# A change to a kernel

A Trainium2 kernel in Tile. Each change is traced through the code before it is run; then its result is given, and at the end why.

## The inputs

From the reference program:

~~~python
D_MODEL = 1024
BATCH = 1
SEQ = 512
DEPTH = 2
GRID_W = 64
CTX_LEN = 256
N_EVEN = (DEPTH + 1) // 2
N_ODD = DEPTH // 2
MLA_HEADS = 8
QK_NOPE_DIM = 64
QK_ROPE_DIM = 32
QK_HEAD_DIM = QK_NOPE_DIM + QK_ROPE_DIM
V_HEAD_DIM = 64
Q_LORA_RANK = 384
KV_LORA_RANK = 256
QK_SCALE = QK_HEAD_DIM ** -0.5
ROPE_BASE = 10000.0
BLOCK_Q = 128
CONV_GROUPS = 8
CONV_GROUP_DIM = 64
CONV_DIM = CONV_GROUPS * CONV_GROUP_DIM
CONV_WIDTH = 3
CONV_OFFSET = Q_LORA_RANK + KV_LORA_RANK + QK_ROPE_DIM
IN_PROJ_DIM = CONV_OFFSET + 3 * CONV_DIM
MIX_OUT_DIM = MLA_HEADS * V_HEAD_DIM + CONV_DIM
FOURIER_GROUPS = 4
FOURIER_GROUP_DIM = D_MODEL // FOURIER_GROUPS
D_FF = ((8 * D_MODEL + 3 * 256 - 1) // (3 * 256)) * 256
EPS = 1e-6
kernel_name = "hybrid_mla_shortconv_fnet_dit_block"
_drawn_inputs = setup_inputs
def setup_inputs(seed: int = 0) -> dict:
    key = jax.random.key(seed)
    ks = jax.random.split(key, 24)
    nrm = jax.random.normal
    f32 = jnp.float32
    D = D_MODEL
    return {
        "x": nrm(ks[0], (BATCH, SEQ, D), f32),
        "c": nrm(ks[1], (BATCH, D), f32),
        "ctx": nrm(ks[2], (BATCH, CTX_LEN, D), f32),
        "c_ctx": nrm(ks[3], (D,), f32),
        "ada_w": nrm(ks[4], (DEPTH, D, 6 * D), f32) * D ** -0.5,
        "ada_b": nrm(ks[5], (DEPTH, 6 * D), f32) * 0.01,
        "norm1_g": 1.0 + 0.02 * nrm(ks[6], (DEPTH, D), f32),
        "norm2_g": 1.0 + 0.02 * nrm(ks[7], (DEPTH, D), f32),
        "w_in": nrm(ks[8], (N_EVEN, D, IN_PROJ_DIM), f32) * D ** -0.5,
        "q_norm_g": 1.0 + 0.02 * nrm(ks[9], (N_EVEN, Q_LORA_RANK), f32),
        "kv_norm_g": 1.0 + 0.02 * nrm(ks[10], (N_EVEN, KV_LORA_RANK), f32),
        "w_uq": nrm(ks[11], (N_EVEN, Q_LORA_RANK, MLA_HEADS * QK_HEAD_DIM), f32) * Q_LORA_RANK ** -0.5,
        "w_ukv": nrm(ks[12], (N_EVEN, KV_LORA_RANK, MLA_HEADS * (QK_NOPE_DIM + V_HEAD_DIM)), f32) * KV_LORA_RANK ** -0.5,
        "q_gain": 1.0 + 0.02 * nrm(ks[13], (N_EVEN, QK_HEAD_DIM), f32),
        "k_gain": 1.0 + 0.02 * nrm(ks[14], (N_EVEN, QK_HEAD_DIM), f32),
        "conv_w": nrm(ks[15], (N_EVEN, CONV_WIDTH, CONV_DIM), f32) * CONV_WIDTH ** -0.5,
        "w_o": nrm(ks[16], (N_EVEN, MIX_OUT_DIM, D), f32) * MIX_OUT_DIM ** -0.5,
        "w_fourier": nrm(ks[17], (N_ODD, D, D), f32) * D ** -0.5,
        "ffn_w1": nrm(ks[18], (DEPTH, D, D_FF), f32) * D ** -0.5,
        "ffn_w3": nrm(ks[19], (DEPTH, D, D_FF), f32) * D ** -0.5,
        "ffn_w2": nrm(ks[20], (DEPTH, D_FF, D), f32) * D_FF ** -0.5,
    }
def setup_inputs(seed=0):
    import zlib
    import numpy as np
    out = dict(_drawn_inputs(seed))
    spreads = {}
    factors = {'ctx': 5.537,
     'norm2_g': 3.807,
     'q_norm_g': 8.0,
     'kv_norm_g': 8.0,
     'q_gain': 8.0,
     'k_gain': 8.0}
    for name, (base, spread) in spreads.items():
        noise = np.random.default_rng([zlib.crc32(name.encode()), seed]).standard_normal(out[name].shape)
        drawn = base * np.exp(spread * noise) if base else spread * noise
        out[name] = __import__('jax').numpy.asarray(drawn.astype(out[name].dtype))
    for name, factor in factors.items():
        out[name] = (out[name] * factor).astype(out[name].dtype)
    return out
~~~

## The kernel

This version passes the check below. Parts that the changes do not touch are left out, as marked.

~~~python
from contextlib import ExitStack
import numpy as np
import concourse.bass as bass
import concourse.tile as tile
from concourse import bass_utils, mybir
from concourse._compat import with_exitstack
F32 = mybir.dt.float32
F32R = mybir.dt.float32r
BF16 = mybir.dt.bfloat16
I32 = mybir.dt.int32
AF = mybir.ActivationFunctionType
ALU = mybir.AluOpType
AX = mybir.AxisListType
P = 128
D = 1024
KT = 8
T = 512
L = 256
H = 8
NOPE = 64
ROPE = 32
HD = 96
QL = 384
KVL = 256
DFF = 2816
FT = DFF // P
HFT = FT // 2
EPS = 1e-6
QK_SCALE = HD ** -0.5
C_N1, C_N2, C_AB, C_QN, C_KVN, C_CW, C_QK, C_MASK = 0, 16, 32, 128, 131, 133, 145, 147
NCOL = 148
RAW = 6
RING = 5
NPE = 1
WARM = 4
WARM2 = 10
WARM3 = 3
WARM4 = 8
CTX_DOTS = 2
ORDER = (1, 2, 3, 4, 0, 5, 6, 7)
A0 = 1
WO_DOTS = 3
FUP = 11
FUP2 = 4
WF_AHEAD = 5
class Ordered:
    def __init__(self, tc, eng):
        self.tc, self.eng, self.on = tc, eng, False
    def __getattr__(self, name):
        fn = getattr(self.eng, name)
        def call(*args, **kw):
            ins = fn(*args, **kw)
            return self.tc.keep_in_program_order(ins) if self.on else ins
        return call
class Core:
    def __init__(self, tc):
        self.tensor, self.vector, self.scalar = (Ordered(tc, e) for e in (tc.nc.tensor, tc.nc.vector, tc.nc.scalar))
        self.gpsimd, self.sync = tc.nc.gpsimd, tc.nc.sync
    def ordered(self, on, *names):
        for nm in names:
            getattr(self, nm).on = on
@with_exitstack
def backbone(ctx: ExitStack, tc: tile.TileContext, a, out):
    nc = Core(tc)
    PSUM = bass.MemoryType.PSUM
    def pool(name, bufs=1, side="left"):
        return tc.alloc_tile_pool(name=name, bufs=bufs, side=side, reuse_waits="tile")
    const = ctx.enter_context(tc.tile_pool(name="const", bufs=1))
    rawp = ctx.enter_context(tc.tile_pool(name="rawp", bufs=RAW))
    ps = {}
    def psum(name):
        if ps:
            ps["pool"].release()
        ps["pool"] = tc.alloc_tile_pool(name=name, bufs=1, space=PSUM, reuse_waits="tile")
    def ps2(name):
        return ps["pool"].tile([P, 2, 512], F32, tag="s2", name=name, bufs=3)
    def ps1(name):
        return ps["pool"].tile([P, 512], F32, tag="b", name=name, bufs=2)
    psum("ps_a")
    def load(src, name):
        t = rawp.tile([P, src.shape[1]], F32, tag="raw", name=name)
        nc.sync.dma_start(out=t, in_=src)
        return t
    def f(ap):
        return ap.bitcast(F32)
    def split(hi, lo, src):
        nc.scalar.copy(hi, src)
        nc.vector.tensor_sub(lo, src, f(hi))
    def mm3(o, l, r, start, stop):
        nc.tensor.matmul(o, l[0], r[0], start=start, stop=False)
        nc.tensor.matmul(o, l[0], r[1], start=False, stop=False)
        nc.tensor.matmul(o, l[1], r[0], start=False, stop=stop)
    def wsplit(wpool, src, name, r_=None):
        if r_ is None:
            r_ = load(src, name)
        n = r_.shape[1]
        hi = wpool.tile([P, n], F32R, tag="whi", name=name + "h")
        lo = wpool.tile([P, n], F32R, tag="wlo", name=name + "l")
        split(hi, lo, r_)
        return hi, lo
    def step(it, n=1):
        for _ in range(n):
            next(it, None)
    ccs = const.tile([P, KT, 2], F32, name="ccs")
    nc.sync.dma_start(out=ccs, in_=a["cc"])
    ident = const.tile([P, P], F32, name="ident")
    nc.sync.dma_start(out=ident, in_=a["ident"])
    cols = const.tile([P, NCOL], F32, name="cols")
    ones = const.tile([P, P], F32, name="ones")
    nc.vector.memset(ones, 1.0)
    nc.scalar.activation(ccs, ccs, AF.Silu)
    pe_id = const.tile([64, ROPE], F32, name="pe_id")
    def col(base, n=1):
        return cols[:, base:base + n]
    x = const.tile([P, KT, T], F32, name="x")
    csil = const.tile([P, D], F32, name="csil")
    junk = const.tile([P, D], BF16, name="junk")
    mod = const.tile([P, 2, 48], F32, name="mod")
    cmod = const.tile([P, 16], F32, name="cmod")
    amod = const.tile([P, 2, 2, KT], F32, name="amod")
    camod = const.tile([P, KT], F32, name="camod")
    def silu_rows(which):
        o = ps2(f"cb{which}")
        for i in range(KT):
            one = ccs[:, i, which:which + 1]
            nc.tensor.matmul(o[:, i // 4, (i % 4) * P:(i % 4 + 1) * P], one.broadcast_to([P, P]), ident, start=True, stop=True)
        return o
    def dot(dst, w, vec):
        tc.keep_in_program_order(
            nc.vector.scalar_tensor_tensor(junk, w, 1.0, vec, op0=ALU.mult, op1=ALU.mult, accum_out=dst))
    def dot_pool(dst, w, vec):
        for s in (slice(0, 512), slice(512, 1024)):
            tc.keep_in_program_order(nc.gpsimd.tensor_mul(w[:, s], w[:, s], vec[:, s]))
            yield
        tc.keep_in_program_order(nc.gpsimd.tensor_add(w[:, 0:512], w[:, 0:512], w[:, 512:1024]))
        yield
        tc.keep_in_program_order(nc.scalar.activation(junk[:, 0:512], w[:, 0:512], AF.Identity, accum_out=dst))
    def scale_cols(dst, sc, gain):
        nc.vector.scalar_tensor_tensor(dst, sc, 1.0, gain, op0=ALU.add, op1=ALU.mult)
    def ada_chunk(l, chunk, by_pool=False):
        m = chunk * 8
        for i in range(8):
            w = load(a["ada"][l, m + i], f"ada{l}_{m + i}")
            if by_pool:
                yield from dot_pool(mod[:, l, m + i:m + i + 1], w, csil)
            else:
                dot(mod[:, l, m + i:m + i + 1], w, csil)
                yield
        nc.vector.tensor_add(mod[:, l, m:m + 8], mod[:, l, m:m + 8], col(C_AB + 48 * l + m, 8))
        if chunk in (1, 4):
            which = 0 if chunk == 1 else 1
            scale_cols(amod[:, l, which, :], mod[:, l, m:m + 8], col((C_N1, C_N2)[which] + 8 * l, 8))
    def small(name, n):
        t = const.tile([P, 32], F32, tag="small", name=name, bufs=6)
        return t[:, :n]
    def rsqrt(dst, v, n, name):
        s = const.tile([P, 64], F32, tag="rs_s", name=name + "s", bufs=2)
        t = const.tile([P, 64], F32, tag="rs_t", name=name + "t", bufs=2)
        s, t = s[:, :n], t[:, :n]
        nc.scalar.activation(s, v, AF.Sqrt)
        nc.vector.reciprocal(s, s)
        nc.vector.scalar_tensor_tensor(t, s, -0.5, s, op0=ALU.mult, op1=ALU.mult)
        nc.vector.tensor_mul(t, t, v)
        nc.vector.scalar_tensor_tensor(dst, t, 1.5, s, op0=ALU.add, op1=ALU.mult)
    def rsqrt_dve(dst, v, n, name):
        y = const.tile([P, 64], F32, tag="rs_s", name=name + "s", bufs=2)[:, :n]
        t = const.tile([P, 64], F32, tag="rs_t", name=name + "t", bufs=2)[:, :n]
        nc.vector.tensor_scalar(y.bitcast(I32), v.bitcast(I32), 1, None, op0=ALU.arith_shift_right)
        nc.vector.tensor_scalar(y.bitcast(I32), y.bitcast(I32), -1.0, float(0x5F3759DF), op0=ALU.mult, op1=ALU.add)
        for j in range(3):
            nc.vector.scalar_tensor_tensor(t, y, -0.5, y, op0=ALU.mult, op1=ALU.mult)
            nc.vector.tensor_mul(t, t, v)
            nc.vector.scalar_tensor_tensor(dst if j == 2 else y, t, 1.5, y, op0=ALU.add, op1=ALU.mult)
    class Sums:
        def __init__(self, wp, n, name, bufs=2, chains=1):
            self.wp, self.name, self.seen, self.i, self.bufs = wp, name, set(), 0, bufs
            self.accs = [wp.tile([P, n], F32, tag="nacc", name=f"{name}acc{i}", bufs=2) for i in range(chains)]
        def add(self, src, t0, t1, last=False):
            chain = self.i % len(self.accs)
            self.i += 1
            a_ = self.accs[chain][:, t0:t1]
            if (chain, t0) in self.seen:
                sq = self.wp.tile([P, t1 - t0], F32, tag="nsq", name=f"{self.name}sq{self.i}", bufs=self.bufs)
                nc.scalar.activation(sq, src, AF.Square)
                if last:
                    self.accs.append(sq)
                else:
                    nc.vector.tensor_add(a_, a_, sq)
            else:
                nc.scalar.activation(a_, src, AF.Square)
                self.seen |= {(chain, t0), (chain, (t0 + t1) // 2)}
        def mean(self, t0, t1, width, dst):
            nt = (t1 - t0) // P
            st = ps1(f"{self.name}st{t0}")
            for t in range(nt):
                s = slice(t0 + t * P, t0 + (t + 1) * P)
                for acc in self.accs:
                    nc.tensor.matmul(st[:, t:t + 1], acc[:, s], ones[:, 0:1], start=acc is self.accs[0], stop=acc is self.accs[-1])
            nc.vector.tensor_scalar(dst, st[:, :nt], 1.0 / width, EPS, op0=ALU.mult, op1=ALU.add)
        def rstd(self, t0, t1, fill=lambda: None, rr=None):
            nt = (t1 - t0) // P
# ... lines 202 to 205 left out
            if rr is None:
                rr = self.wp.tile([P, nt, P], F32, tag="nt", name=f"{self.name}rr{t0}", bufs=2)
# ... lines 208 to 210 left out
            for t in range(nt):
                nc.tensor.transpose(rb[:, t * P:(t + 1) * P], rr[:, t, :], ident)
            return rb[:, 0:t1 - t0]
    def norm_apply(wp, src, rb, A, sh, hi, lo, t0, t1, name):
        def low(k, t):
            nc.vector.scalar_tensor_tensor(lo[:, k, t0:t1], t, sh[:, k:k + 1], f(hi[:, k, t0:t1]), op0=ALU.add, op1=ALU.subtract)
        late = []
        for k in range(KT):
            t = wp.tile([P, t1 - t0], F32, tag="nt", name=f"{name}t{k}", bufs=2)
            nc.vector.scalar_tensor_tensor(t, src[:, k, t0:t1], A[:, k:k + 1], rb, op0=ALU.mult, op1=ALU.mult)
            nc.scalar.activation(hi[:, k, t0:t1], t, AF.Identity, bias=sh[:, k:k + 1])
            if late:
                low(*late.pop())
            late.append((k, t))
        low(*late.pop())
    mixp = pool("mixp")
    mix = mixp.tile([P, KT, T], F32, name="mix")
# ... lines 228 to 230 left out
    h_hi = p1.tile([P, KT, T], F32R, name="h_hi")
    h_lo = p1.tile([P, KT, T], F32R, name="h_lo")
    early = pool("early", side="right")
    xn = early.tile([P, KT, T], F32, name="xn")
    def warm(n):
        o = ps1("warm")
        for i in range(n):
            nc.tensor.matmul(o[:, 0:P], ones, ones, start=True, stop=True)
    nc.ordered(True, "vector", "scalar", "tensor")
    for kk in range(4):
        nc.sync.dma_start(out=x[:, 2 * kk:2 * kk + 2, :], in_=a["xT"][:, 2 * kk:2 * kk + 2, :])
    ccsil = p1.tile([P, D], F32, name="ccsil")
    warm(WARM)
# ... lines 244 to 251 left out
    def pair_cols(m_, k):
        return m_[:, 0:16].rearrange("p (two k) -> p two k", two=2)[:, :, k]
    def mod_load(k):
        if k < NPE:
            rows[k] = [load(a["adap"][k, hh], f"adap{k}_{hh}") for hh in range(2)]
        else:
            rows[k] = [load(a["ada"][0, base + k], f"ada0_{base + k}") for base in (0, 8)]
        rows[k].append(load(a["wqkv"][k], f"wqkv{k}"))
    mod_ps = {}
    def mod_pe(k):
        o = ps1(f"mp{k}")
        for j in range(2):
            for i in range(8):
                nc.tensor.matmul(o[:, 2 * j:2 * j + 2], rows[k][j][:, i * P:(i + 1) * P], ccs[:, i, :], start=(i == 0), stop=(i == 7))
                yield
        mod_ps[k] = o[:, 0:4].rearrange("p (s v) -> p s v", v=2)
    def mod_dot(k, i):
        m = k + 8 * i
        dot(mod0[:, m:m + 1], rows[k][i], csil)
    def mod_finish(k):
        b_ = pair_cols(cols[:, C_AB:C_AB + 16], k)
        if k < NPE:
            nc.vector.tensor_add(pair_cols(cmod, k), mod_ps[k][:, :, 1], b_)
            mk = mod_ps[k][:, :, 0]
        else:
            mk = pair_cols(mod0, k)
        nc.vector.scalar_tensor_tensor(amod0[:, k:k + 1], mk[:, 1:2], bias1[:, k:k + 1], col(C_N1 + k), op0=ALU.add, op1=ALU.mult)
        nc.vector.tensor_add(mod0[:, k:k + 1], mk[:, 0:1], b_[:, 0:1])
    qw = {}
    def qkv_split(k):
        r_ = rows[k][2]
        wh = wr.tile([P, 704], F32R, tag="whi", name=f"wqkvh{k}")
        wl = wr.tile([P, 640], F32R, tag="wlo", name=f"wqkvl{k}")
        nc.scalar.copy(wh[:, 0:672], r_)
        nc.vector.tensor_sub(wl, r_[:, 0:640], f(wh[:, 0:640]))
        nc.vector.tensor_sub(wh[:, 672:704], r_[:, 640:672], f(wh[:, 640:672]))
        qw[k] = wh, wl
    def hi_lo_affine(hk, lk, src, scale, bias, n, name):
        t = p1.tile([P, n], F32, tag="nt", name=name, bufs=2)
        nc.scalar.activation(t, src, AF.Identity, scale=scale, bias=bias)
        nc.scalar.activation(hk, src, AF.Identity, scale=scale, bias=bias)
        return lambda: nc.vector.tensor_sub(lk, t, f(hk))
    order = ORDER
    sums = Sums(early, T, "nx", 4, 2)
    mod_load(order[0])
    nc.sync.dma_start(out=cols, in_=a["cols"])
    nc.sync.dma_start(out=pe_id, in_=a["pe_id"])
    for k in range(KT):
        sums.add(x[:, k, :], 0, T)
# ... lines 301 to 304 left out
    bias1 = p1.tile([P, KT], F32, name="bias1")
# ... lines 306 to 308 left out
    def xnk(k):
        nc.vector.tensor_mul(xn[:, k, :], x[:, k, :], rb)
    mod_dot(order[0], 1)
    nc.vector.tensor_scalar_add(bias1, col(C_AB + 8, KT), 1.0)
    xnk(order[0])
    mod_finish(order[0])
# ... lines 315 to 319 left out
    for n, k in enumerate(order):
# ... lines 321 to 347 left out
        for i in range(2):
            nc.tensor.matmul(ppe, wh[:, 640:704], r[i], start=(n == 0 and i == 0), stop=(n == 7 and i == 1))
    nc.ordered(False, "vector", "scalar", "tensor")
    cq_hi = pk.tile([P, 3, T], F32R, name="cq_hi")
    cq_lo = pk.tile([P, 3, T], F32R, name="cq_lo")
    cl_hi = pk.tile([P, 2, T], F32R, name="cl_hi")
    cl_lo = pk.tile([P, 2, T], F32R, name="cl_lo")
    cc_hi = pk.tile([P, 2, L], F32R, name="cc_hi")
    cc_lo = pk.tile([P, 2, L], F32R, name="cc_lo")
    pe_f = pk.tile([64, T + L], F32, name="pe_f")
    eps_q = pk.tile([P, 4], F32, name="eps_q")
    mkv = pk.tile([P, 6], F32, name="mkv")
    rkv = pk.tile([P, 6], F32, name="rkv")
    def gain_split(src, g, hi, lo):
        nc.scalar.activation(hi, src, AF.Identity, scale=g)
        nc.vector.scalar_tensor_tensor(lo, src, g, f(hi), op0=ALU.mult, op1=ALU.subtract)
    srcs = [(f"wc{ct}_{w}", a["wconv"][ct, w]) for ct in range(3) for w in range(3)]
    srcs += [(f"wkvc{c}", a["wkvc"][c]) for c in range(3)]
# ... lines 366 to 368 left out
    def fetch(n=1):
        for _ in range(n):
            if len(stream) < len(srcs):
                nm, src = srcs[len(stream)]
                stream.append(wsplit(wr, src, nm))
    def weight():
        taken.append(stream[len(taken)])
        return taken[-1]
    fetch(2)
    sq_q, sq_kv = Sums(p1, T, "sq"), None
    for i in range(3):
        gain_split(pq[i], col(C_QN + i), cq_hi[:, i, :], cq_lo[:, i, :])
        sq_q.add(pq[i], 0, T)
    sq_q.mean(0, T, QL, eps_q)
    nc.vector.tensor_scalar_mul(eps_q, eps_q, EPS)
    sq_kv = Sums(p1, T, "skv")
    for i in range(2):
        gain_split(pkv[i], col(C_KVN + i), cl_hi[:, i, :], cl_lo[:, i, :])
        sq_kv.add(pkv[i], 0, T)
    sq_kv.mean(0, T, KVL, mkv[:, 0:4])
# ... lines 389 to 392 left out
    def conv(ct, side_work):
        def one(which, o):
            w = weight()
            for k in range(KT):
                s = slice(k * P, (k + 1) * P)
                mm3(o, (w[0][:, s], w[1][:, s]), (h_hi[:, k, :], h_lo[:, k, :]), k == 0, k == 7)
            fetch()
            side_work()
# ... lines 401 to 404 left out
        cs = p1.tile([P, T], F32, tag="nsq", name=f"cs{ct}", bufs=2)
        nc.scalar.copy(cs, ocu[:, 0, :])
        one(2, ocu[:, 1, :])
        z = cv.tile([P, T + 2], F32, tag="z", name=f"z{ct}", bufs=1)
# ... lines 409 to 411 left out
        y = p1.tile([P, T], F32, tag="nt", name=f"y{ct}", bufs=2)
        w0 = C_CW + 3 * ct
        nc.scalar.activation(y, z[:, 0:T], AF.Identity, scale=col(w0))
        nc.vector.scalar_tensor_tensor(y, z[:, 1:T + 1], col(w0 + 1), y, op0=ALU.mult, op1=ALU.add)
        nc.vector.scalar_tensor_tensor(y, z[:, 2:T + 2], col(w0 + 2), y, op0=ALU.mult, op1=ALU.add)
        nc.vector.tensor_mul(mix[:, ct, :], ob, y)
    ctxT = ctxp.tile([P, KT, L], F32, name="ctxT")
    hc_hi = ctxp.tile([P, KT, L], F32R, name="hc_hi")
    hc_lo = ctxp.tile([P, KT, L], F32R, name="hc_lo")
    nc.sync.dma_start(out=ctxT, in_=a["ctxT"])
    s_ = Sums(p1, L, "nc")
    for k in range(KT):
        s_.add(ctxT[:, k, :], 0, L)
    def ctx_work():
        for k in range(NPE, KT):
            for base in (0, 8):
                w = load(a["ada"][0, base + k], f"adac{base + k}")
                dot(cmod[:, base + k:base + k + 1], w, ccsil)
                yield
            nc.vector.tensor_add(pair_cols(cmod, k), pair_cols(cmod, k), pair_cols(cols[:, C_AB:C_AB + 16], k))
        scale_cols(camod, cmod[:, 8:16], col(C_N1, 8))
        rc = s_.rstd(0, L)
        yield
        norm_apply(p1, ctxT, rc, camod, cmod, hc_hi, hc_lo, 0, L, "nc")
        yield
# ... lines 437 to 452 left out
    for m in range(2):
        gain_split(ckv[m], col(C_KVN + m), cc_hi[:, m, :], cc_lo[:, m, :])
        sc_.add(ckv[m], 0, L)
    nc.gpsimd.memset(pe_f[32:64, T:T + L], 0.0)
# ... lines 457 to 465 left out
    vv_last = last.tile([P, 6, P], F32R, name="vv_last")
    tok = pool("tok", side="right")
    q_tok = tok.tile([P, H, 4, HD], F32, name="q_tok")
    k_tok = tok.tile([P, H, 6, HD], F32, name="k_tok")
    hp = pool("heads", side="right")
    lived = pool("lived", side="right")
    vv = lived.tile([P, 6, H, P], F32R, name="vv")
    qsc = lived.tile([P, 4, H], F32, name="qsc")
    rope_t = lived.tile([P, 2, 4, ROPE], F32, name="rope_t")
    nc.sync.dma_start(out=rope_t, in_=a["rope"])
    grep = lived.tile([P, 4, ROPE], F32, name="grep")
    nc.sync.dma_start(out=grep, in_=a["grep"])
    gtab = lived.tile([P, 4, 4, ROPE], F32, name="gtab")
    for i in range(4):
        g_b = grep[:, i:i + 1, :].broadcast_to([P, 4, ROPE])
        nc.gpsimd.tensor_mul(gtab[:, i, :, :], rope_t[:, i % 2, :, :], g_b)
    def swap(ap):
        v = ap.rearrange("p n (b h e) -> p n b h e", b=2, h=2)
        return v[:, :, :, 0, :], v[:, :, :, 1, :]
    ssq = lived.tile([P, 4, H], F32, name="ssq")
    rq = lived.tile([P, 4, H], F32, name="rq")
    def uq_tile(t, uq, eng):
# ... lines 488 to 494 left out
        sq = pk.tile([P, 768], F32, tag="qsq", name=f"qsq{t}", bufs=2)
# ... lines 496 to 498 left out
        nc.vector.reduce_sum(ssq[:, t, :], sq.rearrange("p (h d) -> p h d", h=H), axis=AX.X)
        nc.vector.tensor_scalar(ssq[:, t, :], ssq[:, t, :], 1.0 / HD, eps_q[:, t:t + 1], op0=ALU.mult, op1=ALU.add)
        qr = q_tok[:, :, t, NOPE:HD]
        xq = pk.tile([P, H, ROPE], F32, tag="xq", name=f"xq{t}", bufs=1)
# ... lines 503 to 508 left out
    def q_scale(t0, t1, how):
        r_, v, q_ = (w[:, t0:t1, :].rearrange("p t h -> p (t h)") for w in (rq, ssq, qsc))
        how(r_, v, (t1 - t0) * H, f"rq{t0}")
        nc.vector.tensor_scalar_mul(q_, r_, QK_SCALE)
    kpe = lived.tile([P, 6, ROPE], F32, name="kpe")
    kr = lived.tile([P, 6, ROPE], F32, name="kr")
    kpe_ss = lived.tile([P, 6], F32, name="kpe_ss")
    ksc = lived.tile([P, 6, H], F32, name="ksc")
    rk = lived.tile([P, 6, H], F32, name="rk")
    rkk = lived.tile([P, 6, H], F32, name="rkk")
    def kpe_work():
        kpe_ps = ps1("kpe_ps")
        for t in range(6):
            nc.tensor.matmul(kpe_ps[:, t * ROPE:(t + 1) * ROPE], pe_f[:, t * P:(t + 1) * P], pe_id, start=True, stop=True)
        nc.scalar.copy(kpe, kpe_ps[:, 0:6 * ROPE].rearrange("p (t r) -> p t r", t=6))
        nc.vector.tensor_mul(kr, kpe, kpe)
        nc.vector.reduce_sum(kpe_ss, kr, axis=AX.X)
        kr2 = pk.tile([P, H, ROPE], F32, tag="xq", name="kr2", bufs=1)[:, 0:4, :]
# ... lines 527 to 532 left out
    def ukv_work():
        ukv = [weight() for k in range(2)]
        for t in range(6):
# ... lines 536 to 542 left out
            for par in range(2):
# ... lines 544 to 546 left out
                nc.scalar.activation(hi, vs, AF.Identity, scale=r_)
                nc.vector.scalar_tensor_tensor(lo, vs, r_, f(hi), op0=ALU.mult, op1=ALU.subtract)
            nc.scalar.copy(k_tok[:, :, t, 0:NOPE], o[:, 0, :].rearrange("p (h d) -> p h d", h=H))
            sq = pk.tile([P, 512], F32, tag="qsq", name=f"ksq{t}", bufs=2)
            nc.scalar.activation(sq, o[:, 0, :], AF.Square, scale=r_)
            nc.vector.reduce_sum(ksc[:, t, :], sq.rearrange("p (h d) -> p h d", h=H), axis=AX.X)
            nc.vector.tensor_scalar(ksc[:, t, :], ksc[:, t, :], kpe_ss[:, t:t + 1], 1.0 / HD, op0=ALU.add, op1=ALU.mult)
    def k_scale():
        kf = ksc.rearrange("p t h -> p (t h)")
        nc.vector.tensor_scalar(kf, kf, EPS, None, op0=ALU.add)
        rsqrt(rk.rearrange("p t h -> p (t h)"), kf, 6 * H, "rk")
        nc.vector.tensor_mul(rkk, rk, rkv.rearrange("p (t o) -> p t o", o=1).broadcast_to([P, 6, H]))
    def scale_k(h, eng):
        kh = k_tok[:, h]
        eng.tensor_mul(kh[:, :, NOPE:HD], kr, rk[:, :, h:h + 1].broadcast_to([P, 6, ROPE]))
        eng.tensor_mul(kh[:, :, 0:NOPE], kh[:, :, 0:NOPE], rkk[:, :, h:h + 1].broadcast_to([P, 6, NOPE]))
    def scale_q(h, eng, t0=0, t1=4):
        qh = q_tok[:, h, t0:t1]
        eng.tensor_mul(qh, qh, qsc[:, t0:t1, h:h + 1].broadcast_to([P, t1 - t0, HD]))
    def residual(m, o, g_, t0=0, t1=T):
        nc.vector.scalar_tensor_tensor(x[:, m, t0:t1], o, g_, x[:, m, t0:t1], op0=ALU.mult, op1=ALU.add)
    heads, pts, probs, outs = {}, {}, {}, {}
    pin = tc.keep_in_program_order
    PARTS = {"q": (0, 4), "qa": (0, 2), "qb": (2, 4), "k0": (0, 3), "k1": (3, 6)}
    def prep(h, nm, bank):
# ... lines 572 to 574 left out
        if key not in heads:
            n = T if q else 768
            heads[key] = (hp.tile([HD, n], F32R, tag=nm[0] + "Th", name=f"{nm}Th{h}", bufs=2),
                          hp.tile([HD, n], F32R, tag=nm[0] + "Tl", name=f"{nm}Tl{h}", bufs=2))
# ... lines 579 to 585 left out
        pin(nc.scalar.activation(hi[:, d], o, AF.Identity, scale=g_))
        return lambda: pin(nc.vector.scalar_tensor_tensor(lo[:, d], o, g_, f(hi[:, d]), op0=ALU.mult, op1=ALU.subtract))
    kpe_work()
    ukv_work()
# ... lines 590 to 609 left out
    s_ps = [ps["pool"].tile([P, 1024], F32, name=f"s_ps{i}") for i in range(2)][::-1]
    t_ps = [ps["pool"].tile([P, 512], F32, name=f"t_ps{i}") for i in range(2)]
    h_ps, pv_ps = (ps["pool"].tile([P, 512], F32, name=nm) for nm in ("h_ps", "pv_ps"))
    def scores(i):
        h, t = divmod(i, 4)
        (qh, ql), (kh, kl) = heads[h, "q"], heads[h, "k"]
        s = slice(t * P, (t + 1) * P)
        o = s_ps[i % 2]
        for c0, n in ((0, 512), (512, 256)):
            d = slice(c0, c0 + n)
            pin(nc.tensor.matmul(o[:, d], qh[:, s], kh[:, d], start=True, stop=False))
            pin(nc.tensor.matmul(o[:, d], qh[:, s], kl[:, d], start=False, stop=False))
            pin(nc.tensor.matmul(o[:, d], ql[:, s], kh[:, d], start=False, stop=True))
    def top(i):
        m = pp_.tile([P, 2], F32, tag="m", name=f"m{i}", bufs=5)
        pin(nc.vector.reduce_max(m[:, 0:1], s_ps[i % 2][:, 0:768], axis=AX.X, negate=True))
        probs[i] = m
    def soft(i):
        m = probs[i]
        p_ = pp_.tile([P, 768], F32, tag="p", name=f"p{i}", bufs=3)
        pin(nc.scalar.activation(p_, s_ps[i % 2][:, 0:768], AF.Exp, bias=m[:, 0:1], accum_out=m[:, 1:2]))
        probs[i] = m, p_
    def normalise(i):
        m, p_ = probs[i]
        pin(nc.vector.reciprocal(m[:, 1:2], m[:, 1:2]))
        pin(nc.gpsimd.tensor_scalar(p_, p_, m[:, 1:2], 1.0, op0=ALU.mult, op1=ALU.mult))
        probs[i] = p_
    def transp(i, half):
        h, t = divmod(i, 4)
        if t == 0 and half == 0:
            pts[h] = (ap_.tile([P, 6, T], F32R, tag="pth", name=f"pth{h}", bufs=2),
                      ap_.tile([P, 6, T], F32R, tag="ptl", name=f"ptl{h}", bufs=2))
# ... lines 642 to 647 left out
        pin(nc.scalar.copy(hi, ov))
        return lambda: pin(nc.vector.tensor_sub(lo, ov, f(hi)))
    def values(h, c0, c1):
        ph, pl = pts[h]
        if c0 == 0:
            outs[h] = pv_ps
        o = outs[h]
        for c in range(c0, c1):
            v = vv_last[:, c, :] if h == H - 1 else vv[:, c, h, :]
            pin(nc.tensor.matmul(o, v, ph[:, c, :], start=(c == 0), stop=False))
            pin(nc.tensor.matmul(o, v, pl[:, c, :], start=False, stop=(c == 5)))
    def head_out(h):
        o = outs.pop(h)
        pair, r0 = h // 2, 64 * (h % 2)
        main, part = slice(r0, r0 + 64), slice(64 - r0, 128 - r0)
        av = mix[:, 4 + pair, :]
        pin(nc.scalar.copy(av[main], o[part]))
        pin(nc.vector.tensor_add(av[main], o[main], av[main]))
    NI = 4 * H
# ... lines 667 to 691 left out
    def ada2():
        yield from ada_chunk(0, 3, True)
        yield
        yield from ada_chunk(0, 4)
# ... lines 696 to 721 left out
    end_hl = [convh.tile([P, 2, T], F32R, name=f"end_{nm}") for nm in ("hi", "lo")]
    mix_hl = [ap_.tile([P, 6, T], F32R, tag=tag, name=f"mix_{tag}", bufs=2) for tag in ("pth", "ptl")]
    mixs = []
    def mix_split(k):
        hi, lo = (w[:, k, :] for w in mix_hl) if k < 6 else (w[:, k - 6, :] for w in end_hl)
        split(hi, lo, mix[:, k, :])
        mixs.append((hi, lo))
    def last_tile(i):
        for fn in [transp(i, half) for half in range(2)]:
            fn()
# ... lines 732 to 737 left out
    last_tile(NI - 2)
    ring = pool("ring", RING, side="right")
    last_tile(NI - 1)
    wo = [wsplit(ring, a["wo"][m], f"wo{m}") for m in range(4)]
    o_ps = s_ps[0].rearrange("p (two n) -> p two n", two=2)
    def bank(o, i, t0, t1):
        if t1 - t0 == T:
            return o[:, i, :]
        return o[t0 // (t1 - t0)][:, 0, i * (t1 - t0):(i + 1) * (t1 - t0)]
    def out_proj(o, w, i, k0, k1, t0=0, t1=T):
        for k in range(k0, k1):
            s = slice(k * P, (k + 1) * P)
            mm3(bank(o, i, t0, t1), (w[0][:, s], w[1][:, s]), [v[:, t0:t1] for v in mixs[k]], k == 0, k == 7)
# ... lines 751 to 756 left out
    def normed(name, l, which, sums=None):
        hi = main.tile([P, KT, T], F32R, tag="hh", name=name + "hi")
        lo = main.tile([P, KT, T], F32R, tag="hl", name=name + "lo")
        sums = sums or Sums(main, T, name)
        def finish(t0, t1, rb_=None):
            if rb_ is None:
                rb_ = sums.rstd(t0, t1)
            norm_apply(main, x, rb_, amod[:, l, which, :], mod[:, l, 24 * which:24 * which + 8], hi, lo, t0, t1, f"{name}{t0}")
        return hi, lo, sums, finish
    HALVES = ((0, T // 2), (T // 2, T))
    nf = normed("nf0", 0, 1)
    for k in range(4, KT):
        mix_split(k)
    for mp in range(KT // 2):
        o = o_ps if not mp else ps2(f"o{mp}") if mp < 3 else [ps2(f"o{mp}_{half}") for half in range(2)]
        if mp in (1, 2):
            wo += [wsplit(ring, a["wo"][2 * mp + 2 + i], f"wo{2 * mp + 2 + i}") for i in range(2)]
        step(m2, WO_DOTS if mp < 3 else 100)
        for t0, t1 in (HALVES if mp == 3 else [(0, T)]):
# ... lines 776 to 788 left out
    def gated(l, half):
        return [gfn.tile([P, HFT, T], F32R, tag=nm, name=f"{nm}{l}_{half}") for nm in ("gh", "gl")]
    def ffn_w(l, half, j, nm):
        return wsplit(ring, a[nm][l, half * HFT + j], f"{nm}{l}_{half}_{j}")
    def gate(sl, up_, g_, j):
        if up_ is not None:
            nc.vector.tensor_mul(sl, up_, sl)
        split(g_[0][:, j, :], g_[1][:, j, :], sl)
    def ffn(l, nf_, after, filler, nfill, first=None):
        hh, hl = nf_[0], nf_[1]
        it = filler
        for half in range(2):
            gh, gl = first[0] if first and half == 0 else gated(l, half)
            def up(fts, halves, ws=None):
# ... lines 803 to 812 left out
                for j in fts:
                    sl = gfn.tile([P, T], F32, tag="sl", name=f"sl{l}_{half}_{j}", bufs=2)
# ... lines 815 to 827 left out
            for mp in range(KT // 2):
                last = half == 1 and mp == KT // 2 - 1 and not nxt
                o = [ps2(f"f2{l}_{half}_{mp}_{i}") for i in range(2)] if last else ps2(f"f2{l}_{half}_{mp}")
                ws = [[wsplit(ring, a["w2"][l, half, 2 * mp + i][:, c0 * P:c1 * P], f"w2{l}_{half}_{2 * mp + i}_{c0}")
                       for c0, c1 in ((0, 6), (6, 11))] for i in range(2)]
                for t0, t1 in (HALVES if last else [(0, T)]):
                    for i in range(2):
                        m = 2 * mp + i
                        for k in range(HFT):
                            w, s = ws[i][k // 6], slice((k % 6) * P, (k % 6 + 1) * P)
                            mm3(bank(o, i, t0, t1), (w[0][:, s], w[1][:, s]), (gh[:, k, t0:t1], gl[:, k, t0:t1]), k == 0, k == HFT - 1)
                    for i in range(2):
                        m = 2 * mp + i
                        residual(m, bank(o, i, t0, t1), mod[:, l, 40 + m:41 + m], t0, t1)
                        if half == 1:
                            if nxt:
                                nxt(m)
                            else:
                                nc.sync.dma_start(out=out[:, m, t0:t1], in_=x[:, m, t0:t1])
                step(it, nfill)
        step(it, 1000)
    def fill0():
        yield from ada_chunk(0, 5)
        for chunk in range(6):
            yield from ada_chunk(1, chunk)
    g1, sh1 = amod[:, 1, 0, :], mod[:, 1, 0:8]
    gained = {}
    def gain_x():
        sums = Sums(main, T, "nm1")
        hi = main.tile([P, KT, T], F32R, tag="hh", name="nm1hi")
        lo = main.tile([P, KT, T], F32R, tag="hl", name="nm1lo")
        gained.update(sums=sums, hi=hi, lo=lo)
        def block(m):
            sums.add(x[:, m, :], 0, T)
            gain_split(x[:, m, :], g1[:, m:m + 1], hi[:, m, :], lo[:, m, :])
        return block
    ffn(0, nf, gain_x, fill0(), 3)
    fo = pool("fourier", side="right")
    dft = [w.rearrange("p (j c) -> p j c", j=2) for w in wsplit(ring, a["dft"], "dft")]
    ct_ = [w.rearrange("p (j c) -> p j c", j=4) for w in wsplit(ring, a["ctab"], "ctab")]
    st_ = [w.rearrange("p (j c) -> p j c", j=4) for w in wsplit(ring, a["stab"], "stab")]
    v1h = gfn.tile([P, 4, 4, 256], F32R, tag="gh", name="v1h")
    v1l = gfn.tile([P, 4, 4, 256], F32R, tag="gl", name="v1l")
    pairs = fo.tile([P, KT + 2, 2], F32, name="pairs")
    nc.gpsimd.memset(pairs, 0.0)
    nc.vector.tensor_scalar_mul(pairs[:, 0:KT, 0], sh1, float(np.sqrt(T)))
    nc.vector.tensor_add(pairs[:, KT:KT + 2, 0], f(dft[0][:, :, 128]), f(dft[1][:, :, 128]))
    pairs_h = fo.tile([P, KT + 2, 2], F32R, name="pairs_h")
    pairs_l = fo.tile([P, KT + 2, 2], F32R, name="pairs_l")
    split(pairs_h, pairs_l, pairs)
    def first(o, t, gs):
        s = slice(t * P, (t + 1) * P)
        for g in gs:
            for j in range(2):
                mm3(o[:, g // 2, (g % 2) * 256:(g % 2) * 256 + 256], [gained[nm][:, 2 * g + j, s] for nm in ("hi", "lo")],
                    (dft[0][:, j, :], dft[1][:, j, :]), j == 0, j == 1)
    v1_ps = [ps2(f"v1_{t}") for t in range(2)]
    for t in range(2):
        first(v1_ps[t], t, range(3))
    rtok = fo.tile([P, 4], F32, name="rtok")
    gained["sums"].mean(0, T, D, rtok)
    rsqrt(rtok, rtok, 4, "rtok")
    for t in range(4):
        if t < 2:
            first(v1_ps[t], t, (3,))
            o = v1_ps[t]
        else:
            o = ps2(f"v1_{t}")
            first(o, t, range(4))
        ov = o.rearrange("p two n -> p (two n)")
        gain_split(ov, rtok[:, t:t + 1], v1h[:, t].rearrange("p g c -> p (g c)"), v1l[:, t].rearrange("p g c -> p (g c)"))
    z_hl = [main.tile([P, 9 * 258 + 1024], F32R, tag=tag, name=f"z_{tag}") for tag in ("hh", "hl")]
    zh_, zl_ = (w[:, 0:9 * 258].rearrange("p (j n) -> p j n", j=9) for w in z_hl)
    extra = [w[:, 9 * 258:] for w in z_hl]
    zs = []
    for j in range(9):
        if j % 2 == 0:
            o2 = ps2(f"z{j}")
        rows = 4 if j == 8 else P
        zo = o2[0:rows, j % 2, 0:258]
        tab = st_ if 4 <= j < 8 else ct_
        for t in range(4):
            if j == 8:
                w = (v1h[:, t, :, 128], v1l[:, t, :, 128])
            else:
                c0 = 0 if j < 4 else 128
                w = (v1h[:, t, j % 4, c0:c0 + 128], v1l[:, t, j % 4, c0:c0 + 128])
            mm3(zo, w, (tab[0][:, t, :], tab[1][:, t, :]), t == 0, t == 3 and tab is st_)
        for i in range(0 if tab is st_ else 2):
            if j < 4:
                w = [w[:, i, 0:128] for w in dft], [w[:, 2 * j + i, :] for w in (pairs_h, pairs_l)]
            else:
                w = [w[:, i:KT:2, 0] for w in (pairs_h, pairs_l)], [w[:, KT + i, :] for w in (pairs_h, pairs_l)]
            mm3(zo[:, 0:2], *w, False, i == 1)
        zh, zl = zh_[0:rows, j, :], zl_[0:rows, j, :]
        split(zh, zl, zo)
        zs.append((zh, zl))
    wn = rawp.tile([4, D], F32, tag="raw", name="wn")
    nc.sync.dma_start(out=wn, in_=a["wnyq"])
    wnh = fo.tile([4, D], F32R, name="wnh")
    wnl = fo.tile([4, D], F32R, name="wnl")
    split(wnh, wnl, wn)
    nf = normed("nf1", 1, 1)
    g2, sh2 = amod[:, 1, 1, :], mod[:, 1, 24:32]
    g_first = gated(1, 0)
    xa = [w[:, HFT - KT:HFT, :] for w in g_first]
    bias_sb = fo.tile([P, 4], F32, name="bias_sb")
    b_acc = [fo.tile([P, P], F32, tag="b_acc", name=f"b_acc{i}", bufs=2) for i in range(4)]
    rtab = fo.tile([P, T], F32, name="rtab")
    def wf_prep(m):
        w = load(a["wf"][m], f"wf{m}")
        wa, wb = w[:, 0:512], w[:, 512:1024]
        pm = rawp.tile([P, 1024], F32, tag="raw", name=f"pm{m}")
        nc.vector.tensor_add(pm[:, 0:512], wa, wb)
        nc.vector.scalar_tensor_tensor(pm[:, 512:1024], wa, col(C_MASK), wb, op0=ALU.mult, op1=ALU.subtract)
        return pm
    pms = [wf_prep(m) for m in range(KT)]
    split(*extra, pms[WF_AHEAD])
    wfs = [wsplit(ring, None, f"wf{m}", pms[m]) for m in range(WF_AHEAD)] + [extra]
    w_raw, w_first, late = [], [], []
    def first_w():
        j, i = divmod(len(w_first), 2)
        nm = ("w1", "w3")[i]
        w = load(a[nm][1, j], f"{nm}1_0_{j}")
        w_first.append(wsplit(ring, None, f"{nm}1_0_{j}", w))
        w_raw.append(w.rearrange("p (k c) -> p k c", c=P))
        nc.gpsimd.tensor_mul(w_raw[-1], w_raw[-1], sh2.rearrange("p (k o) -> p k o", o=1).broadcast_to([P, KT, P]))
    def first_bias(n):
        nc.vector.reduce_sum(b_acc[n], w_raw[n].rearrange("p k c -> p c k"), axis=AX.X)
    def follow(m):
        gain_split(x[:, m, :], g2[:, m:m + 1], xa[0][:, m, :], xa[1][:, m, :])
        nf[2].add(x[:, m, :], 0, T, m == KT - 1)
    nc.ordered(True, "vector")
    for m in range(KT):
        if m + WF_AHEAD + 1 < KT:
            wfs.append(wsplit(ring, None, f"wf{m + WF_AHEAD + 1}", pms[m + WF_AHEAD + 1]))
        elif len(w_first) < 2:
            first_w()
        wh, wl = wfs[m]
        o = ps2(f"fo{m}")
        op_, om = o[:, 0, 0:258], o[:, 1, 0:258]
        ms = slice(m * P, (m + 1) * P)
        for g in range(4):
            s = slice(512 + g * P, 512 + (g + 1) * P)
            mm3(om, (wh[:, s], wl[:, s]), zs[4 + g], g == 0, g == 3)
        for g in range(4):
            s = slice(g * P, (g + 1) * P)
            mm3(op_, (wh[:, s], wl[:, s]), zs[g], g == 0, False)
        mm3(op_, (wnh[:, ms], wnl[:, ms]), zs[8], False, True)
        mi = main.tile([P, 258], F32, tag="nt", name=f"mi{m}", bufs=2)
        nc.scalar.copy(mi, om)
        tt = gfn.tile([P, T], F32, tag="sl", name=f"tt{m}", bufs=2)
        nc.vector.tensor_sub(tt[:, 0:257], op_[:, 0:257], mi[:, 0:257])
        nc.vector.tensor_add(tt[:, 257:512][:, ::-1], op_[:, 1:256], mi[:, 1:256])
        if late:
            follow(late.pop())
        residual(m, tt, mod[:, 1, 16 + m:17 + m])
        late.append(m)
    first_w()
    follow(late.pop())
    f_ps = [ps2(f"f1_first{j}") for j in range(2)]
    def first_up():
        for j, i, k0, k1 in ((0, 0, 0, 7), (0, 1, 0, 7), (0, 0, 7, 8), (0, 1, 7, 8), (1, 0, 0, 8), (1, 1, 0, 8)):
            for k in range(k0, k1):
                mm3(f_ps[j][:, i, :], [v[:, k * P:(k + 1) * P] for v in w_first[2 * j + i]], [v[:, k, :] for v in xa], k == 0, k == 7)
                yield
    nc.ordered(True, "tensor")
    products = first_up()
    step(products, FUP)
    def fill():
        first_w()
        step(products, FUP2)
    rr = gfn.tile([P, 4, P], F32, tag="sl", name="nf1rr", bufs=2)
    rb1 = nf[2].rstd(0, T, fill, rr)
    step(products, 100)
    nc.ordered(False, "tensor")
    nc.scalar.copy(rtab, rb1)
    first_bias(0)
    first_bias(1)
    nf[3](*HALVES[0], rb1[:, 0:T // 2])
    w_next = {(2, nm): ffn_w(1, 0, 2, nm) for nm in ("w1", "w3")}
    nf[3](*HALVES[1], rb1[:, T // 2:T])
    b_ps = ps1("f1_bias")
    for j in range(2):
        if j:
            first_bias(2)
            first_bias(3)
        for n in (2 * j, 2 * j + 1):
            nc.tensor.matmul(b_ps[:, n:n + 1], b_acc[n], ones[:, 0:1], start=True, stop=True)
        nc.vector.tensor_copy(bias_sb[:, 2 * j:2 * j + 2], b_ps[:, 2 * j:2 * j + 2])
        t1, t3 = (gfn.tile([P, T], F32, tag="sl", name=f"first{j}_{i}", bufs=2) for i in range(2))
        nc.vector.tensor_mul(t1, f_ps[j][:, 0, :], rtab)
        nc.scalar.activation(t1, t1, AF.Silu, bias=bias_sb[:, 2 * j:2 * j + 1])
        nc.vector.tensor_mul(t3, f_ps[j][:, 1, :], rtab)
        nc.vector.scalar_tensor_tensor(t1, t3, bias_sb[:, 2 * j + 1:2 * j + 2], t1, op0=ALU.add, op1=ALU.mult)
        gate(t1, None, g_first, j)
    nc.ordered(False, "vector")
    ffn(1, nf, lambda: None, iter(()), 0, (g_first, w_next))
    fo.release()
    main.release()
    ring.release()
    convh.release()
    last.release()
    gfn.release()
    ps["pool"].release()
def _constants():
# ... lines 1034 to 1055 left out
    for v in (np.cos(ang), np.sin(ang)):
        v = v / np.sqrt(512.0)
        v[:, 257] = 0.0
        out.append(v)
    out[1][:, 0] = 0.0
    out[1][:, 256] = 0.0
    out = [np.ascontiguousarray(v.astype(np.float32).reshape(4, P, 258).transpose(1, 0, 2).reshape(P, 1032)) for v in out]
    return rope, np.ascontiguousarray(dft), out[0], out[1]
def _layout(inp):
    A = np.ascontiguousarray
    g = {k: np.asarray(v) for k, v in inp.items()}
    r = {}
    def feat(v):
        return v.reshape(-1, P).T
    r["pe_id"] = np.concatenate([np.eye(ROPE, dtype=np.float32)] * 2, axis=0)
    qk = np.zeros((P, 2), np.float32)
# ... lines 1072 to 1110 left out
    r["w2"] = A(g["ffn_w2"].reshape(2, 2, HFT, P, KT, P).transpose(0, 1, 4, 3, 2, 5).reshape(2, 2, KT, P, HFT * P))
    wf = g["w_fourier"][0].reshape(4, 256, D)
    both = np.zeros((2, 4, P, D), np.float32)
    both[0] = wf[:, 0:128]
    both[1, :, 1:] = wf[:, 255:128:-1]
    r["wf"] = A(both.reshape(2, 4, P, KT, P).transpose(3, 2, 0, 1, 4).reshape(KT, P, 1024))
    r["wnyq"] = A(wf[:, 128])
    return r
def kernel(**inputs):
    import concourse.bacc as _bacc
    nc = _bacc.Bacc("TRN2", target_bir_lowering=False, num_devices=1)
    arrays = _layout(inputs)
    aps = {k: nc.dram_tensor("in_" + k, v.shape, F32, kind="ExternalInput").ap() for k, v in arrays.items()}
    out = nc.dram_tensor("out_x", (P, KT, T), F32, kind="ExternalOutput").ap()
    with tile.TileContext(nc) as tc:
        backbone(tc, aps, out)
    res = bass_utils.run_bass_kernel_spmd(nc, [{"in_" + k: v for k, v in arrays.items()}], core_ids=[0])
    got = np.asarray(res.results[0]["out_x"])
    return np.ascontiguousarray(got.transpose(2, 1, 0).reshape(1, T, D))
~~~

## The check

Each version is built for the chip and then run in the instruction-level simulator with its race detector on. The run must end, and the outputs must be finite and agree with the reference within bounds. A version can fail by a data race, a semaphore race, a deadlock, NaN or inf, wrong values, a read of memory that it has not written, or a refusal by the build. The simulator fills memory that was never written with NaN and refuses most reads of bytes that still belong to an earlier tile. Tile gives a tile its slot at its first write; tiles of one tag take their slots in the order in which the code first writes them, while other ready work may be reordered; a deadlock over slots is found when the kernel is built. The race detector takes semaphore waits and drains, with what follows from them, as order. Queue order serves between TensorE's matmuls and transposes, except in the row-tile case below; on another engine it does not order a compute instruction's write after an earlier compute instruction's read, whatever the distance. It also counts as data races, when nothing orders them, two engines on one PSUM bank and 32-partition quadrant, reads included; two matmuls from different row tiles of one tiling mode into one bank and quadrant; and two Pool instructions in which different Q7 cores both read or both write the same 16 partitions, the cores being counted from each operand's start partition. A wait on an engine's compute instruction covers its earlier compute instructions. Most reads of SBUF or PSUM bytes last written under another tensor's name are refused, padding included.

## Change 1, to the kernel above

~~~diff
--- before.py
+++ after.py
@@ -40,9 +40,9 @@
 ORDER = (1, 2, 3, 4, 0, 5, 6, 7)
 A0 = 1
 WO_DOTS = 3
-FUP = 11
+FUP = 9
 FUP2 = 4
-WF_AHEAD = 5
+PM_EARLY = 4
 class Ordered:
     def __init__(self, tc, eng):
         self.tc, self.eng, self.on = tc, eng, False
@@ -881,10 +881,25 @@
             for j in range(2):
                 mm3(o[:, g // 2, (g % 2) * 256:(g % 2) * 256 + 256], [gained[nm][:, 2 * g + j, s] for nm in ("hi", "lo")],
                     (dft[0][:, j, :], dft[1][:, j, :]), j == 0, j == 1)
+    pms, wfs = {}, {}
+    def wf_prep(m):
+        w = load(a["wf"][m], f"wf{m}")
+        wa, wb = w[:, 0:512], w[:, 512:1024]
+        pm = rawp.tile([P, 1024], F32, tag="raw", name=f"pm{m}")
+        nc.vector.tensor_add(pm[:, 0:512], wa, wb)
+        nc.vector.scalar_tensor_tensor(pm[:, 512:1024], wa, col(C_MASK), wb, op0=ALU.mult, op1=ALU.subtract)
+        pms[m] = pm
+    def wf_split(m):
+        wfs[m] = wsplit(ring, None, f"wf{m}", pms.pop(m))
+    for m in range(PM_EARLY):
+        wf_prep(m)
+    for m in range(2):
+        wf_split(m)
     v1_ps = [ps2(f"v1_{t}") for t in range(2)]
     for t in range(2):
         first(v1_ps[t], t, range(3))
     rtok = fo.tile([P, 4], F32, name="rtok")
+    nc.ordered(True, "vector", "scalar")
     gained["sums"].mean(0, T, D, rtok)
     rsqrt(rtok, rtok, 4, "rtok")
     for t in range(4):
@@ -896,6 +911,13 @@
             first(o, t, range(4))
         ov = o.rearrange("p two n -> p (two n)")
         gain_split(ov, rtok[:, t:t + 1], v1h[:, t].rearrange("p g c -> p (g c)"), v1l[:, t].rearrange("p g c -> p (g c)"))
+        if t == 1:
+            for m in range(PM_EARLY, 6):
+                wf_prep(m)
+    wn = rawp.tile([4, D], F32, tag="raw", name="wn")
+    nc.sync.dma_start(out=wn, in_=a["wnyq"])
+    wnh = fo.tile([4, D], F32R, name="wnh")
+    wnl = fo.tile([4, D], F32R, name="wnl")
     z_hl = [main.tile([P, 9 * 258 + 1024], F32R, tag=tag, name=f"z_{tag}") for tag in ("hh", "hl")]
     zh_, zl_ = (w[:, 0:9 * 258].rearrange("p (j n) -> p j n", j=9) for w in z_hl)
     extra = [w[:, 9 * 258:] for w in z_hl]
@@ -922,11 +944,15 @@
         zh, zl = zh_[0:rows, j, :], zl_[0:rows, j, :]
         split(zh, zl, zo)
         zs.append((zh, zl))
-    wn = rawp.tile([4, D], F32, tag="raw", name="wn")
-    nc.sync.dma_start(out=wn, in_=a["wnyq"])
-    wnh = fo.tile([4, D], F32R, name="wnh")
-    wnl = fo.tile([4, D], F32R, name="wnl")
-    split(wnh, wnl, wn)
+        if j == 1:
+            wfs[5] = extra
+            split(*extra, pms.pop(5))
+            split(wnh, wnl, wn)
+        if j in (2, 4):
+            wf_prep(5 + j // 2)
+        if j == 6:
+            wf_split(2)
+    nc.ordered(False, "scalar")
     nf = normed("nf1", 1, 1)
     g2, sh2 = amod[:, 1, 1, :], mod[:, 1, 24:32]
     g_first = gated(1, 0)
@@ -934,16 +960,6 @@
     bias_sb = fo.tile([P, 4], F32, name="bias_sb")
     b_acc = [fo.tile([P, P], F32, tag="b_acc", name=f"b_acc{i}", bufs=2) for i in range(4)]
     rtab = fo.tile([P, T], F32, name="rtab")
-    def wf_prep(m):
-        w = load(a["wf"][m], f"wf{m}")
-        wa, wb = w[:, 0:512], w[:, 512:1024]
-        pm = rawp.tile([P, 1024], F32, tag="raw", name=f"pm{m}")
-        nc.vector.tensor_add(pm[:, 0:512], wa, wb)
-        nc.vector.scalar_tensor_tensor(pm[:, 512:1024], wa, col(C_MASK), wb, op0=ALU.mult, op1=ALU.subtract)
-        return pm
-    pms = [wf_prep(m) for m in range(KT)]
-    split(*extra, pms[WF_AHEAD])
-    wfs = [wsplit(ring, None, f"wf{m}", pms[m]) for m in range(WF_AHEAD)] + [extra]
     w_raw, w_first, late = [], [], []
     def first_w():
         j, i = divmod(len(w_first), 2)
@@ -957,10 +973,11 @@
     def follow(m):
         gain_split(x[:, m, :], g2[:, m:m + 1], xa[0][:, m, :], xa[1][:, m, :])
         nf[2].add(x[:, m, :], 0, T, m == KT - 1)
-    nc.ordered(True, "vector")
+    for m in (3, 4):
+        wf_split(m)
     for m in range(KT):
-        if m + WF_AHEAD + 1 < KT:
-            wfs.append(wsplit(ring, None, f"wf{m + WF_AHEAD + 1}", pms[m + WF_AHEAD + 1]))
+        if m < 2:
+            wf_split(m + 6)
         elif len(w_first) < 2:
             first_w()
         wh, wl = wfs[m]
~~~

### Trace

**Step 1. Hunks, in order.**
- Constants: `FUP` 11 to 9, `WF_AHEAD` removed, `PM_EARLY = 4` added.
- Before `v1_ps`: dicts `pms` and `wfs`, functions `wf_prep` (two `raw` tiles each) and `wf_split` (one `whi`/`wlo` pair of `ring`). Preps 0 to 3 and splits 0 and 1 run here. Vector and scalar ordering goes on before `mean`.
- After `gain_split` at t = 1: preps 4 and 5. After the t loop: the `wn` load (`raw`) and the tiles `wnh`, `wnl` (`fo`).
- z loop: j = 1 splits pm5 into `extra` and splits `wn`. j = 2 and 4 prep 6 and 7. j = 6 splits pm2. Scalar ordering goes off afterwards.
- The old list-based preparation is removed.
- Before the m loop: splits 3 and 4. At m = 0 and 1: splits 6 and 7. The separate `ordered(True, "vector")` is removed.

**Step 2. Names and keys.** Preps cover 0-3, 4-5, `5 + 2//2 = 6` and `5 + 4//2 = 7`. Pops are 0, 1, 5, 2, 3, 4, 6, 7: each once and after its prep. `wfs` gains 0, 1, 5, 2, 3, 4 before the m loop, then 6 and 7. `wh, wl = wfs[m]` finds every key, and key 5 holds `extra`, a two-element list. No printed use of `WF_AHEAD` remains. The inner `m` under t = 1 disturbs neither `t` nor `ov`. In the z loop, `w` is rebound before each use.

**Step 3. Can the six `raw` slots deadlock?** The first-write order is w0, pm0, w1, pm1, w2, pm2, w3, pm3, w4, pm4, w5, pm5, wn, w6, pm6, w7, pm7. A w tile is released by its own prep's two vector operations.
- Early preps: before pm3 is finished, pm0, pm1, pm2, w3 and pm3 are live, five slots. Splits 0 and 1 then free pm0 and pm1.
- t = 1: pm2, pm3, pm4, w5 and pm5 are live, five. Then wn joins pm2-pm5, again five.
- j = 1 frees pm5 and wn, leaving pm2, pm3, pm4.
- j = 2: w6 and pm6 make five, then four remain.
- j = 4: pm2, pm3, pm4, pm6, w7, pm7 make six, exactly the pool. None needs `wf_split(2)` at j = 6 first, because `wsplit(ring, None, ..., pms.pop(5))`-style reads are not what frees the slot here. That wording is corrected next.

**Step 4. Correction to the last clause.** pm5 is freed by `split(*extra, pms.pop(5))` and wn by `split(wnh, wnl, wn)`, both at j = 1 and both before w6 in the code. The sixth slot is therefore free without any later instruction. After splits 2, 3 and 4 only pm6 and pm7 remain, so the `first_w` loads at m = 2 and 3 have room.

**Step 5. Can the five `ring` slots deadlock under the new ordering?** The sequence is dft, ctab, stab, wf0, wf1: five. wf2 at j = 6 needs a release. dft is read by `first`, by the `pairs` addition, and in the z loop only in the `if j < 4` branch. j = 8 takes the `else` branch, which reads `pairs_h` and `pairs_l`. Its last reader is thus at j = 3, so the ordered scalar copy of wf2 waits only on earlier work. Splits of z7 and z8 stand behind that copy without being needed by it.

wf3 and wf4 follow the loop, where stab (last read j = 7) and ctab (last read j = 8) end. No matmul there waits on the later splits. wf6 at m = 0 waits for wf0's matmuls, which need `zs`, `wnh` and a PSUM slot, all supplied by earlier vector and scalar work. The ordered vector subtraction of wf6 stands before `tt0`, and the m = 0 matmuls do not need `tt0`. wf7 at m = 1 waits for wf1 in the same way. At m = 2, wf2, 3, 4, 6, 7 fill the ring, and `first_w` waits for wf2's matmuls, which fo2's PSUM slot allows.

**Step 6. Do PSUM slots close a cycle with ordered scalar and vector?** `s2` has three slots. v1_0, v1_1 and v1_2 fill them. v1_3 needs the t = 0 `gain_split`, which precedes preps 4 and 5. z0 follows v1_1's release, z2 v1_2's, z4 v1_3's, z6 z0's, z8 z2's. Each release comes from a split earlier in program order. Preps in between wait only for loads and the slots counted in step 3. fo0 follows z4's release, before the m loop. The edges all point forward.

**Step 7. Is `extra` written into bytes still owned by nm1?** `z_hl` reuses tags `hh` and `hl`. Its first write is the j = 0 split, after all `first` products that read `gained`. The j = 1 write starts at column 9·258 = 2322 and covers 1024 columns. The z blocks end at column 2321, so the regions are disjoint. The wf5 matmuls at m = 5 read exactly that range, under the same tile.

**Step 8. Are `wn` and the early preps complete before their readers?** `wn` is written by `dma_start` under its own tile. `split` reads all 4 x 1024 elements, and `wnh`, `wnl` are first read at m = 0. pm is written in two halves of 512, covering 1024, and w has 1024 columns. `col(C_MASK)` was loaded long before. Operands are SBUF, start at partition 0, and the dtypes are those of the removed block, so nothing new arises for the engines.

**Step 9. Does turning on ordering remove a wait?** The call still issues the instruction and then passes it to `keep_in_program_order`. Tensor tracking on the tiles is not switched off by any printed line. The Trainium skill's Vector engine page says same-engine read-after-write needs more than queue order; the tile accesses supplying those edges remain declared.

**Step 10. `FUP = 9`.** Products 8 to 14 read `w_first[1]`, present since m = 3. One `fill` call, which the four `b_acc` tiles fit, gives 13 products. The remaining 19 come from `step(products, 100)`. At the pause, both banks of `f_ps[0]` have open groups. The statistics go to other tiles, so no start flag clears them. The PSUM page of the Trainium skill confines that clearing to the bank and quadrants written. The k = 7 products now fall after the `rstd` work, still before `f_ps` is read. The middle of `rstd` is left out and no claim is made on it.

**Step 11. Space.** No tile is enlarged and `fo`, `main`, `ring` and `rawp` keep their contents; only first-write times move.

**Step 12. Weighing.** No fault was found. The riskiest access is pm7's write at j = 4, which takes the sixth `raw` slot while vector order is on. It is closed by `split(*extra, pms.pop(5))` and `split(wnh, wnl, wn)` at j = 1. Next is wf2's ring slot, closed by dft's last use at j = 3. The forecast is a pass, with the remaining doubt on the unseen parts of `rstd` and slot handling.

Verdict before the run: it passes the check (chance of passing: 86 in 100).

### Result

The version passed the check.

## Why change 1 passed

A near version deadlocked:

~~~text
DeadlockException: Deadlock detected!
Tile pm7_6024 (needed by I-6025, InstTensorTensor from kernel.py::52) is waiting for a slot of tag 'raw' of pool 'rawp' (bufs=6); all of that tag's slots are held by pm2_5764, pm3_5769, pm4_5850, pm6_5984, wf7_6022, wn_5912.
Tile fo0_6120 (needed by I-6121, InstMatmult from kernel.py::52) is waiting for a slot of tag 's2' of pool 'ps_c' (bufs=3); all of that tag's slots are held by z4_6007, z6_6041, z8_6076.
Tile wf4h_6112 (needed by I-6114, InstTensorCopy from kernel.py::52) is waiting for a slot of tag 'whi' of pool 'ring' (bufs=5); all of that tag's slots are held by stabh_5738, wf0h_5772, wf1h_5776, wf2h_6058, wf3h_6108.
[cut]
~~~

From that version to this one:

~~~diff
--- before.py
+++ after.py
@@ -948,8 +948,8 @@
             wfs[5] = extra
             split(*extra, pms.pop(5))
+            split(wnh, wnl, wn)
         if j in (2, 4):
             wf_prep(5 + j // 2)
         if j == 6:
-            split(wnh, wnl, wn)
             wf_split(2)
     nc.ordered(False, "scalar")
~~~

The tightest place is tag `raw`, with six slots. At j = 4, `wf_prep(5 + j // 2)` needs wf7 and then pm7 while pm2, pm3, pm4 and pm6 are live, which makes six. It fits because `split(wnh, wnl, wn)` at j = 1 has already released wn, and `split(*extra, pms.pop(5))` has released pm5, and both stand before wf6's prep in the code.

The near version splits wn at j = 6. The message lists exactly pm2, pm3, pm4, pm6, wf7 and wn as holders while pm7 waits for a seventh slot. wf7 is freed only after both of pm7's vector writes. `nc.ordered(True, "vector", "scalar")` puts those writes ahead of the vector half of every later split, including wn's `tensor_sub` and pm2's, so no holder can leave.

The waits of fo0 and wf4h are likely consequences. z4 is held at least by the vector subtraction of j = 5, which stands behind pm7's writes.

The deciding rule comes from the code and the message: with vector order on, the slot of a tile that the vector engine writes must not depend for its release on work that stands later on that engine. Tile finds this cycle at build time, so no program reaches a chip.

The trace in hindsight. The last clause of step 3 is false as written, since the split that reads pm5 is what frees its slot; step 4 withdraws it. 

Step 4 decided the case. It corrects the loose last clause of step 3 and shows pm5 and wn leaving at j = 1, before wf6. Step 3's count of six at j = 4 matches the near version's holders once wn is added as the seventh demand. Step 12 names that same access and the line that keeps it safe.

The pass settles the slot doubts of steps 5 and 6 for this build order. The "One `fill` call" of step 10 rests on left-out lines of `rstd`, though four `w_first` entries being needed agrees with it: 9 + 4 = 13, leaving 19 of 32. Step 9 assumes that dependency tracking stays on in `keep_in_program_order`, whose body is not printed. The simulator's acceptance fits that and settles nothing about the chip.

To carry over. When preparation work is moved into a region where an engine is pinned to program order, count the tag's live tiles at each new first write. Check that no slot it needs depends for its release on instructions standing later in that order.
